# A change to a kernel

A Trainium2 kernel in Tile. Each change is traced through the code before it is run; then its result is given, and at the end why.

## The inputs

From the reference program:

~~~python
D_MODEL = 1024
BATCH = 1
SEQ = 128
DEPTH = 1
DEC_BATCH = 1
DEC_SEQ = 1024
PAST_LEN = 128
GRID_W = 64
POOL_GROUPS = 4
POOL_GROUP_WIDTH = 128
POOL_WIDTH = POOL_GROUPS * POOL_GROUP_WIDTH
POOL_WINDOWS = (2, 4, 8, 16)
LRU_WIDTH = D_MODEL
LRU_HEADS = 16
LRU_HEAD_DIM = LRU_WIDTH // LRU_HEADS
CONV_WIDTH = 4
CONV_LEFT = 2
LRU_C = 8.0
N_EXPERTS = 16
EXPERT_FF = 2048
CAPACITY_FACTOR = 2
N_MOD = 6
IN_WIDTH = POOL_WIDTH + LRU_WIDTH + 2 * D_MODEL
EPS = 1e-6
kernel_name = 'hybrid_pool_rglru_ecmoe_diffusion_step'
_drawn_inputs = setup_inputs
def setup_inputs(seed: int = 0) -> dict:
    key = jax.random.key(seed)
    ks = jax.random.split(key, 32)
    f32 = jnp.float32
    D, P, R, H, Dh, E, F = D_MODEL, POOL_WIDTH, LRU_WIDTH, LRU_HEADS, LRU_HEAD_DIM, N_EXPERTS, EXPERT_FF
    def nrm(k, shape, s):
        return jax.random.normal(k, shape, f32) * s
    a0 = jax.random.uniform(ks[19], (DEPTH, 2, R), f32, 0.9, 0.999)
    return {
        'x_prompt': nrm(ks[0], (BATCH, SEQ, D), 1.0),
        'x_sample': nrm(ks[1], (DEC_BATCH, DEC_SEQ, D), 1.0),
        'state_lru': nrm(ks[2], (DEC_BATCH, DEPTH, 2, R), 0.5),
        'c': nrm(ks[3], (DEC_BATCH, D), 1.0),
        'c_ctx': nrm(ks[4], (D,), 1.0),
        'norm1_g': 1.0 + nrm(ks[5], (DEPTH, D), 0.02),
        'norm2_g': 1.0 + nrm(ks[6], (DEPTH, D), 0.02),
        'final_g': 1.0 + nrm(ks[7], (D,), 0.02),
        'w_mod': nrm(ks[8], (DEPTH, D, N_MOD * D), 0.5 * D ** -0.5),
        'b_mod': nrm(ks[9], (DEPTH, N_MOD * D), 0.02),
        'w_in': nrm(ks[10], (DEPTH, D, IN_WIDTH), D ** -0.5),
        'pool_w': nrm(ks[11], (DEPTH, POOL_GROUPS, POOL_GROUP_WIDTH, POOL_GROUP_WIDTH), POOL_GROUP_WIDTH ** -0.5),
        'pool_scale': 1.0 + nrm(ks[12], (DEPTH, P), 0.02),
        'conv_w': nrm(ks[13], (DEPTH, CONV_WIDTH, R), CONV_WIDTH ** -0.5),
        'conv_b': nrm(ks[14], (DEPTH, R), 0.02),
        'lru_wr': nrm(ks[15], (DEPTH, 2, H, Dh, Dh), Dh ** -0.5),
        'lru_br': nrm(ks[16], (DEPTH, 2, R), 0.02),
        'lru_wi': nrm(ks[17], (DEPTH, 2, H, Dh, Dh), Dh ** -0.5),
        'lru_bi': nrm(ks[18], (DEPTH, 2, R), 0.02),
        'lru_lambda': jnp.log(a0) - jnp.log1p(-a0),
        'w_br_pool': nrm(ks[20], (DEPTH, P, D), P ** -0.5),
        'w_br_lru': nrm(ks[21], (DEPTH, R, D), R ** -0.5),
        'w_out': nrm(ks[22], (DEPTH, D, D), D ** -0.5),
        'router_w': nrm(ks[23], (DEPTH, D, E), D ** -0.5),
        'exp_w1': nrm(ks[24], (DEPTH, E, D, F), D ** -0.5),
        'exp_w3': nrm(ks[25], (DEPTH, E, D, F), D ** -0.5),
        'exp_w2': nrm(ks[26], (DEPTH, E, F, D), F ** -0.5),
    }
def setup_inputs(seed=0):
    import zlib
    import numpy as np
    out = dict(_drawn_inputs(seed))
    spreads = {}
    factors = {'state_lru': 6.698,
     'norm1_g': 3.91,
     'norm2_g': 8.0,
     'final_g': 7.812,
     'pool_scale': 8.0,
     'lru_br': 8.0,
     'lru_bi': 7.358,
     'conv_b': 3.486}
    for name, (base, spread) in spreads.items():
        noise = np.random.default_rng([zlib.crc32(name.encode()), seed]).standard_normal(out[name].shape)
        drawn = base * np.exp(spread * noise) if base else spread * noise
        out[name] = jnp.asarray(drawn.astype(out[name].dtype))
    for name, factor in factors.items():
        out[name] = (out[name] * factor).astype(out[name].dtype)
    return out
~~~

## The kernel

This version passes the check below. Parts that the changes do not touch are left out, as marked.

~~~python
from contextlib import ExitStack
import concourse.bass as bass
import concourse.tile as tile
from concourse import mybir
from concourse._compat import with_exitstack
from concourse.masks import make_identity
F32 = mybir.dt.float32
F32R = mybir.dt.float32r
BF16 = mybir.dt.bfloat16
I32 = mybir.dt.int32
U32 = mybir.dt.uint32
AF = mybir.ActivationFunctionType
OP = mybir.AluOpType
# ... lines 14 to 16 left out
P = 128
D = 1024
KD = D // P
SP = 128
SL = 1024
T = SP + SL
NT = T // P
CH = 384
NCH = T // CH
PW = 512
KP = PW // P
E = 16
# ... lines 29 to 32 left out
S = CAP + PCAP
EPS = 1e-6
LW = 1161
LT = 1158
# ... lines 37 to 40 left out
def hybrid_step_kernel(ctx: ExitStack, tc: tile.TileContext, x_prompt, x_sample, state_lru, c, c_ctx,
# ... lines 42 to 45 left out
    V, A, G, PE, SY = nc.vector, nc.scalar, nc.gpsimd, nc.tensor, nc.sync
    def x_rows(i):
        return x_prompt[0] if i == 0 else x_sample[0, (i - 1) * P:i * P, :]
    const = ctx.enter_context(tc.tile_pool(name="const", bufs=1))
    dram = ctx.enter_context(tc.tile_pool(name="dram", bufs=1, space=DRAM))
    tpp = ctx.enter_context(tc.tile_pool(name="tpp", bufs=2, space=PSUM))
    ctx.enter_context(tc.manual_schedule())
    def tp_tile():
        return tpp.tile([P, 512], F32, name="tp")
    yh_d = dram.tile([KD, P, T], F32R, name="yh_d")
    yl_d = dram.tile([KD, P, T], F32R, name="yl_d")
    m_d = dram.tile([KD, P, T], F32, name="m_d")
    g2_d = dram.tile([KD, P, T], F32, name="g2_d")
    rows_d = dram.tile([8, D], F32, name="rows_d")
    hn_d = dram.tile([T, D], F32, name="hn_d")
    x3_d = dram.tile([SL, D], F32, name="x3_d")
    wstk = ExitStack()
    wp = wstk.enter_context(tc.tile_pool(name="wp", bufs=4, side="right"))
    p1 = ExitStack()
# ... lines 65 to 70 stand in the diff
        return bass.AP(tensor=ap.tensor, offset=ap.offset, ap=[[P, n], [1, P]])
    IA, ofs = {}, 0
    for nm, ap, n in (("c", c, 8), ("ctx", c_ctx, 8), ("n1", norm1_g, 8), ("n2", norm2_g, 8),
# ... lines 74 to 90 stand in the diff
        return col_a[:, IA[nm] + j:IA[nm] + j + 1]
    def cb(nm, j):
        return col_b[:, IB[nm] + j:IB[nm] + j + 1]
    lamc = col_a[:, IA["lam"]:IA["lam"] + 16]
    nk = const.tile([P, 16], F32, name="nk")
    pk = const.tile([P, 16], F32, name="pk")
    l_a = ini.tile([P, 16], F32, name="l_a")
    l_e = ini.tile([P, 16], F32, name="l_e")
    l_z = ini.tile([P, 16], F32, name="l_z")
    l_q = ini.tile([P, 16], F32, name="l_q")
    def softplus():
        A.activation(l_a, lamc, AF.Abs)
        A.activation(l_e, l_a, AF.Exp, scale=-1.0)
        V.tensor_scalar(l_z, l_e, 2.0, None, op0=OP.add)
        V.reciprocal(l_z, l_z)
        V.tensor_tensor(l_z, l_e, l_z, op=OP.mult)
        V.tensor_tensor(l_q, l_z, l_z, op=OP.mult)
        V.tensor_scalar(l_a, l_q, 1.0 / 17.0, 1.0 / 15.0, op0=OP.mult, op1=OP.add)
        for n in (13, 11, 9, 7, 5, 3, 1):
            V.tensor_tensor(l_a, l_a, l_q, op=OP.mult)
            V.tensor_scalar(l_a, l_a, 1.0 / n, None, op0=OP.add)
        V.tensor_tensor(l_a, l_a, l_z, op=OP.mult)
        V.tensor_scalar(l_e, lamc, -1.0, 0.0, op0=OP.mult, op1=OP.max)
        V.scalar_tensor_tensor(l_a, l_a, 2.0, l_e, op0=OP.mult, op1=OP.add)
        V.tensor_scalar(pk, l_a, 8.0, None, op0=OP.mult)
        V.tensor_scalar(nk, l_a, -8.0, None, op0=OP.mult)
    def rms(ss, tag, n):
# ... lines 118 to 120 left out
        def go(s, which=(0, 1)):
# ... lines 122 to 127 left out
            V.tensor_tensor(q[:, s], q[:, s], v[:, s], op=OP.mult)
            V.tensor_tensor(q[:, s], q[:, s], r[:, s], op=OP.add)
            V.tensor_scalar(q[:, s], q[:, s], 0.5, None, op0=OP.mult)
            V.reciprocal(r[:, s], q[:, s])
        return r, go
    modc = const.tile([P, 3, 2, 16], F32, name="modc")
    s1 = const.tile([P, 2, KD], F32, name="s1")
    modcol = const.tile([P, 8, KD], F32, name="modcol")
    st_c = const.tile([P, 2, KD], F32, name="st_c")
    ss1 = const.tile([P, NT], F32, name="ss1")
    ss2 = const.tile([P, NT], F32, name="ss2")
    ss3 = const.tile([P, NT], F32, name="ss3")
    rs1, go1 = rms(ss1, "a", NT)
    rs2, go2 = rms(ss2, "b", NT)
    rs3, go3 = rms(ss3, "c", NT)
    pa = ExitStack()
# ... lines 144 to 161 stand in the diff
        PE.matmul(out, whi, xlo, start=False, stop=False)
        PE.matmul(out, wlo, xhi, start=False, stop=last)
    hn_hi = big.tile([P, KD, T], F32R, name="hn_hi", tag="H1")
    hn_lo = big.tile([P, KD, T], F32R, name="hn_lo", tag="H2")
    wm = w_mod[0]
    pmod = ExitStack()
    mrp = pmod.enter_context(tc.tile_pool(name="mrp", bufs=1, side="right"))
    def mod_cols(g, a0, na, mrow):
        t = tp_tile()
        for a in range(na):
            PE.transpose(t[:, 4 * a:4 * a + 4], mrow[:, a * P:(a + 1) * P], ident[:4, :4])
        tv = t[:, :4 * na].rearrange("p (a r) -> p a r", r=4)
        bm = col_b[:, IB["bm"] + g * 16 + a0:IB["bm"] + g * 16 + a0 + na]
        mtmp = mrp.tile([P, na, 2], F32, name="mtmp", bufs=2)
        V.tensor_tensor(mtmp, tv[:, :, 0:2], bm[:, :, None].to_broadcast([P, na, 2]), op=OP.add)
        V.tensor_tensor(modc[:, g, :, a0:a0 + na].rearrange("p z a -> p a z"), tv[:, :, 2:4], mtmp, op=OP.add)
# ... lines 178 to 198 stand in the diff
            need.append((i, w[:, c0:c0 + P], KP if kind == "bp" else KD, P))
    raws, spl = {}, {}
    issued = [0]
# ... lines 202 to 209 stand in the diff
    def do_split(n):
# ... lines 211 to 219 stand in the diff
        for k in range(kt):
            mm3(a3[:, ch, :CH], hi[:, k, :], lo[:, k, :], xh[:, k, cs], xl[:, k, cs], k == 0, k == kt - 1)
            if hook is not None:
                hook(k)
    def dense(w, kt, xh, xl):
        a3 = acc_tile()
        for ch in range(NCH):
            dense_chunk(a3, w, kt, xh, xl, ch)
# ... lines 228 to 246 stand in the diff
    tpb = tp_tile()
    PE.transpose(tpb[:, :n_b], par_b[:n_b], ident[:n_b, :n_b])
    V.tensor_copy(col_b[:, :n_b], tpb[:, :n_b])
# ... lines 250 to 346 stand in the diff
    sgp = psg.enter_context(tc.tile_pool(name="sgp", bufs=2))
    lw = ExitStack()
    lp = lw.enter_context(tc.tile_pool(name="lp", bufs=1))
    vpad = lp.tile([P, LW], F32, name="vpad")
    for a, b in ((0, 2), (LL, LL + 2), (1156, LW)):
        G.memset(vpad[:, a:b], 0.0)
    graw = lp.tile([P, 4, P], F32, name="graw")
    G.memset(graw, 0.0)
    LR = {}
    def load_gates(j):
        for m, w in enumerate((lru_wr, lru_wi)):
            for h in range(2):
                SY.dma_start(graw[h * 64:(h + 1) * 64, 2 * m:2 * m + 2, h * 64:(h + 1) * 64],
                             w[0, :, 2 * j + h].rearrange("z d e -> d z e"))
    def v_evac(a3):
        A.copy(vpad[:, 2:2 + SP], a3[:, 0, :SP])
        A.copy(vpad[:, 132:132 + 256], a3[:, 0, SP:CH])
        A.copy(vpad[:, 388:388 + 768].rearrange("p (a b) -> p a b", a=2), a3[:, 1:3, :CH])
    def conv(j):
        vc = lp.tile([P, LT], F32, name="vc", bufs=2)
        V.tensor_scalar(vc, vpad[:, 2:2 + LT], ca("cw", 16 + j), ca("cb", j), op0=OP.mult, op1=OP.add)
        for k, o in ((0, 0), (1, 1), (3, 3)):
            V.scalar_tensor_tensor(vc, vpad[:, o:o + LT], ca("cw", 8 * k + j), vc, op0=OP.mult, op1=OP.add)
        vhi = lp.tile([P, LT], F32R, name="vhi")
        vlo = lp.tile([P, LT], F32R, name="vlo")
        V.tensor_copy(vhi, vc)
        G.tensor_tensor(vlo, vc, vhi.bitcast(F32), op=OP.subtract)
        ghi = lp.tile([P, 4, P], F32R, name="ghi")
        glo = lp.tile([P, 4, P], F32R, name="glo")
        V.tensor_copy(ghi, graw)
        V.tensor_tensor(glo, graw, ghi.bitcast(F32), op=OP.subtract)
        if j + 1 < KD:
            load_gates(j + 1)
        LR[j] = (vc, vhi, vlo, ghi, glo)
    def gates(j):
        vc, vhi, vlo, ghi, glo = LR[j]
        gt = []
        for m in range(4):
            a3 = acc_tile()
            for ch in range(3):
                cs = slice(ch * 386, (ch + 1) * 386)
                mm3(a3[:, ch, :386], ghi[:, m, :], glo[:, m, :], vhi[:, cs], vlo[:, cs], True, True)
            r = lp.tile([P, LT], F32, name="gate", bufs=5)
# ... lines 390 to 395 stand in the diff
            A.activation(t, gt[z], AF.Tanh, scale=pk[:, 8 * z + j:8 * z + j + 1])
            tt.append(t)
        for z in range(2):
            A.activation(gt[z], gt[z], AF.Exp, scale=nk[:, 8 * z + j:8 * z + j + 1])
            q = lp.tile([P, LT], F32, name="lq", bufs=1)
            A.activation(q, gt[z], AF.Square)
            V.scalar_tensor_tensor(tt[z], q, 1.0, tt[z], op0=OP.add, op1=OP.mult)
        for z in range(2):
            G.tensor_tensor(gt[2 + z], gt[2 + z], vc, op=OP.mult)
        for z in range(2):
            A.activation(tt[z], tt[z], AF.Sqrt)
            V.tensor_tensor(gt[2 + z], gt[2 + z], tt[z], op=OP.mult)
        LR[j] = (gt, tt)
    def scans(j):
        gt, tt = LR.pop(j)
        for z in range(2):
            for n, (a, b) in enumerate(((0, SP), (LL, LL + SL))):
                init = 0.0 if n == 0 else cb("state", 8 * z + j)
                o, aa, uu = (t[:, a:b] for t in (tt[z], gt[z], gt[2 + z]))
                if z:
                    o, aa, uu = o[:, ::-1], aa[:, ::-1], uu[:, ::-1]
                V.tensor_tensor_scan(o, aa, uu, init, op0=OP.mult, op1=OP.add)
        V.tensor_copy(st_c[:, 0, j:j + 1], tt[0][:, SP - 1:SP])
        V.tensor_copy(st_c[:, 1, j:j + 1], tt[1][:, 0:1])
        yh = lp.tile([P, T], F32R, name="yh", tag="lq", bufs=1)
        yl = lp.tile([P, T], F32R, name="yl", tag="gate", bufs=5)
        for a, b, o in ((0, SP, 0), (LL, LL + SL, SP)):
            n = b - a
            V.tensor_tensor(tt[0][:, a:b], tt[0][:, a:b], tt[1][:, a:b], op=OP.add)
            V.tensor_copy(yh[:, o:o + n], tt[0][:, a:b])
            G.tensor_tensor(yl[:, o:o + n], tt[0][:, a:b], yh[:, o:o + n].bitcast(F32), op=OP.subtract)
        G.dma_start(yh_d[j], yh)
        G.dma_start(yl_d[j], yl)
# ... lines 429 to 432 left out
    PADT = PADL + 144
    pool_sb = {}
    def pool_setup():
        dp = pdp.enter_context(tc.tile_pool(name="dp", bufs=1, reuse_waits="tile"))
        pool_sb["dp"] = dp
        yp = dp.tile([P, 2, KP, T], F32R, name="yp", tag="D")
        pool_sb["yh"], pool_sb["yl"] = yp[:, 0], yp[:, 1]
        pp = pool_sb["pool"] = ppk.enter_context(tc.tile_pool(name="pp", bufs=1, reuse_waits="tile"))
        pool_sb["pad"] = ppad = pp.tile([P, PADT], F32, name="ppad")
# ... lines 442 to 447 stand in the diff
                for q in range(w // 2):
# ... lines 449 to 460 stand in the diff
        pro = ppad[:, PADL + 8:PADL + 8 + SP]
        A.copy(pro, a3[:, 0, :SP])
        A.copy(lat[:, 0:4], a3[:, 0, SP:CH].rearrange("p (r c) -> p r c", c=GW))
        for q in range(2):
            A.copy(lat[:, 4 + 6 * q:10 + 6 * q], a3[:, 1 + q, :CH].rearrange("p (r c) -> p r c", c=GW))
        cur, a, b = ppad, 0, PADT
        bufs = [pp.tile([P, PADT], F32, name=f"pw{i}") for i in range(2)]
        for n in range(g + 1):
            nx = bufs[n % 2]
            l, r = (1, 0) if n == 0 else (1 << (n - 1), 1 << (n - 1))
            V.tensor_tensor(nx[:, a + l:b - r], cur[:, a:b - r - l], cur[:, a + l + r:b], op=OP.add)
            cur, a, b = nx, a + l, b - r
        pl = bufs[(g + 1) % 2][:, :T]
        cl = cur[:, :PADL].rearrange("p (r c) -> p r c", c=80)[:, :, 8:8 + GW]
        cp = cur[:, PADL + 8:PADL + 8 + SP]
        pll = pl[:, SP:].rearrange("p (r c) -> p r c", c=GW)
        icb = pool_sb["icl"][:, g, None, :].to_broadcast([P, 16, GW])
        V.tensor_tensor(pll, cl, icb, op=OP.mult)
# ... lines 479 to 484 stand in the diff
        V.tensor_tensor(plo, pl, ph.bitcast(F32), op=OP.subtract)
        pool_sb[g] = (pl, ph, plo)
    def pool_mm(g):
        pl, ph, plo = pool_sb[g]
        a3 = acc_tile()
        for ch in range(NCH):
            cs = slice(ch * CH, (ch + 1) * CH)
            mm3(a3[:, ch, :CH], pool_sb["pwh"][:, g, :], pool_sb["pwl"][:, g, :], ph[:, cs], plo[:, cs], True, True)
        A.activation(pl.rearrange("p (a b) -> p a b", a=3), a3[:, :, :CH], AF.Copy, scale=cb("ps", g))
        V.tensor_copy(pool_sb["yh"][:, g, :], pl)
        G.tensor_tensor(pool_sb["yl"][:, g, :], pl, pool_sb["yh"][:, g, :].bitcast(F32), op=OP.subtract)
    mod_ps = {}
    def mod_block(q, h, w):
        t = mod_ps.setdefault(q, tp_tile() if h == 0 else None)
        hi, lo = w
        for k in range(4):
            kk = 4 * h + k
            PE.matmul(t[:, :256], cond[:, kk, :], hi[:, k, :], start=kk == 0, stop=False)
            PE.matmul(t[:, :256], cond[:, kk, :], lo[:, k, :], start=False, stop=kk == KD - 1)
        if h:
            mrow = mrp.tile([4, 256], F32, name="mrow", bufs=2)
            A.copy(mrow, t[:4, :256])
            later.append([5, lambda: mod_cols(1 + q // 8, 2 * (q % 8), 2, mrow)])
    def mod_rows():
        for z in range(2):
            V.tensor_copy(modcol[:, z, :], modc[:, 1, z, :8])
            V.scalar_tensor_tensor(modcol[:, 2 + z, :], modc[:, 2, z, :8], 1.0, col_a[:, IA["n2"]:IA["n2"] + KD],
# ... lines 512 to 522 stand in the diff
        return g
    g1s = {}
    late = []
# ... lines 526 to 542 stand in the diff
            d[0] -= 1
            if d[0] <= 0:
# ... lines 545 to 560 stand in the diff
            a3 = dense(w, KP, pool_sb["yh"], pool_sb["yl"])
        elif kind == "bl":
            a3 = acc_tile()
            hi, lo = w
            for ch in range(NCH):
                cs = slice(ch * CH, (ch + 1) * CH)
                for k in range(KD):
                    PE.matmul(a3[:, ch, :CH], hi[:, k, :], y_hi[:, k, cs], start=k == 0, stop=False)
                    PE.matmul(a3[:, ch, :CH], lo[:, k, :], y_hi[:, k, cs], start=False, stop=False)
            for ch in range(NCH):
                cs = slice(ch * CH, (ch + 1) * CH)
                for k in range(KD):
                    PE.matmul(a3[:, ch, :CH], hi[:, k, :], y_lo[:, k, cs], start=False, stop=k == KD - 1)
        else:
            a3 = dense(w, KD, hn_hi, hn_lo)
        for f in late:
            f()
# ... lines 578 to 603 stand in the diff
            G.dma_start(m_d[j], g1s.pop(j))
        else:
            g = sgp.tile([P, T], F32, name="sg")
            m = sgp.tile([P, T], F32, name="sg")
            G.dma_start(g, g2_d[j])
# ... lines 609 to 622 stand in the diff
    pw = ExitStack()
    acc2 = pw.enter_context(tc.tile_pool(name="acc2", bufs=6, space=PSUM))
# ... lines 625 to 642 stand in the diff
    x2p = route.tile([P, D], F32, name="x2p")
    lg = route.tile([P, NT, E], F32, name="lg")
    pgv = route.tile([P, 2], F32, name="pgv")
    pgf = route.tile([P, 2], F32, name="pgf")
    pgi = route.tile([P, 2], I32, name="pgi")
    lgv = route.tile([P, E], F32, name="lgv")
    lgi = route.tile([P, E], I32, name="lgi")
    lgn = route.tile([P, E], I32, name="lgn")
    mx = route.tile([P, NT], F32, name="mx")
# ... lines 652 to 654 left out
    G.iota(iof, pattern=[[1, P]], base=1, channel_multiplier=0, allow_small_or_imprecise_dtypes=True)
    sp = ctx.enter_context(tc.tile_pool(name="sp", bufs=1, side="right"))
# ... lines 657 to 661 left out
    gt = sp.tile([P, 8, E], BF16, name="gt")
    eq = sp.tile([P, 8, E], BF16, name="eq")
    sta = sp.tile([P, 8, E], F32, name="sta")
    stb = sp.tile([P, 8, E], F32, name="stb")
    for n in range(15):
        for j in range(4):
            G.memset(bits[:, n, j:j + 1], j << (28 - 2 * n))
    G.memset(th, 0.0)
    G.memset(met, 1.0)
    prk = ExitStack()
# ... lines 672 to 696 stand in the diff
        ps = acc2.tile([P, 512], F32, name="a2")
        ts = slice(i * P, (i + 1) * P)
        for k in range(KD):
            mm3_t(ps, mg_hi[:, k, ts], mg_lo[:, k, ts], wo_hi[:, k, hs], wo_lo[:, k, hs], k == 0, k == KD - 1)
            for f in mid if k == 3 else ():
                f()
        tmp = tk.tile([P, 512], F32, name="tmp", bufs=1)
        V.tensor_tensor(tmp, ps, g1r[z][:, hs], op=OP.mult)
        (G if z else V).tensor_tensor(x2s[i][:, hs], x2s[i][:, hs], tmp, op=OP.add)
    def mm3_t(out, xhi, xlo, whi, wlo, first, last):
        PE.matmul(out, xhi, whi, start=first, stop=False)
        PE.matmul(out, xlo, whi, start=False, stop=False)
        PE.matmul(out, xhi, wlo, start=False, stop=last)
# ... lines 710 to 716 left out
        A.activation(hns[i], x2s[i], AF.Square, accum_out=ss2[:, i:i + 1])
# ... lines 718 to 721 left out
        V.tensor_tensor(hn, hn, mrows[z][1], op=OP.add)
# ... lines 723 to 749 left out
        V.tensor_reduce(m, l, axis=AX.X, op=OP.max)
# ... lines 751 to 754 left out
        V.tensor_reduce(m, l, axis=AX.X, op=OP.add)
# ... lines 756 to 762 left out
    G.iota(iop, pattern=[[0, 1]], base=1, channel_multiplier=1, allow_small_or_imprecise_dtypes=True)
    V.tensor_scalar(tri, iof, iop, None, op0=OP.is_lt)
    upto = route.tile([P, P], BF16, name="upto")
    V.tensor_scalar(upto, iof, iop, None, op0=OP.is_ge)
# ... lines 767 to 778 left out
    def first_rank(i, a, b, c):
# ... lines 780 to 785 left out
        if a <= i < b:
            s = slice(i * P, (i + 1) * P)
            V.scalar_tensor_tensor(beat[:, s], arow[:, s], m, tri, op0=OP.is_equal, op1=OP.mult,
                                   accum_out=wins[:, i, 3:4])
# ... lines 790 to 836 left out
        for n, src in enumerate((pval, pixf)):
# ... lines 838 to 845 left out
        V.tensor_scalar(pgf, pgf, 1.0, None, op0=OP.add)
    later = []
# ... lines 848 to 907 left out
    raw, hl = {}, {}
    def load_chunk(n):
        if n < NC:
            r = ew.tile([P, 8, 256], F32, name="raw", bufs=RB)
# ... lines 912 to 915 left out
            hl[n] = (ew.tile([P, 8, 256], F32R, name="hi", bufs=HB), ew.tile([P, 8, 256], BF16, name="lo", bufs=HB))
            A.copy(hl[n][0], raw[n])
    def split_lo(n, m=6):
        if 0 <= n < NC:
            hi, lo = hl[n]
# ... lines 921 to 935 left out
    def x_fetch(src, idx, tag="xg"):
        xg = ew.tile([P, D], F32, name="xg", tag=tag, bufs=2 if tag == "rows" else 1)
        G.indirect_dma_start(out=xg, out_offset=None, in_=src,
                             in_offset=bass.IndirectOffsetOnAxis(ap=idx, axis=0))
# ... lines 940 to 958 left out
    V.tensor_reduce(rank, wins, axis=AX.X, op=OP.add)
    V.tensor_scalar(rank, rank, 1.0, None, op0=OP.add)
# ... lines 961 to 970 left out
    ep = pe.enter_context(tc.tile_pool(name="ep", bufs=1, reuse_waits="tile"))
# ... lines 972 to 990 left out
        V.tensor_tensor(gt, l8, tb, op=OP.is_gt)
        V.tensor_tensor(eq, l8, tb, op=OP.is_equal)
# ... lines 993 to 1004 left out
        V.scalar_tensor_tensor(stb, stb, float(CAP), stb, op0=OP.is_le, op1=OP.mult)
        V.tensor_tensor(slo, sta, stb, op=OP.add)
# ... lines 1007 to 1025 left out
    def x_parts(xf, eng=G):
# ... lines 1027 to 1033 left out
    def products(ws, x2, xb, first, last, step=None):
        for a, w, k0 in ws:
            for r in range(2):
                for k in range(8):
                    kk = k0 + k
# ... lines 1039 to 1042 left out
        for a, w, k0 in ws:
            for r in range(2):
                for k in range(8):
                    kk = k0 + k
# ... lines 1047 to 1061 left out
        G.indirect_dma_start(out=x3_d[:, :], out_offset=bass.IndirectOffsetOnAxis(ap=lgi[:, e:e + 1], axis=0),
                             in_=rows, in_offset=None, compute_op=OP.add)
    def finish_prompt(g):
# ... lines 1065 to 1070 left out
        for h in range(2):
            hs = slice(h * 512, (h + 1) * 512)
# ... lines 1073 to 1077 left out
        for h in range(2):
            hs = slice(h * 512, (h + 1) * 512)
# ... lines 1080 to 1090 left out
    for e in range(E):
# ... lines 1092 to 1095 left out
        for fb in range(4):
            hs = []
# ... lines 1098 to 1127 left out
            hf = ep.tile([P, 4, 2 * S], F32R, name=f"hh{fb}")
# ... lines 1129 to 1172 left out
    A.dma_start(fg, bass.AP(tensor=final_g.tensor, offset=final_g.offset, ap=[[0, P], [1, D]]))
# ... lines 1174 to 1178 left out
            x3s[i] = ew.tile([P, 8, 256], F32, name="raw", bufs=RB).rearrange("p a b -> p (a b)")[:, :D]
# ... lines 1180 to 1182 left out
            os[i] = ew.tile([P, 8, 256], F32R, name="hi", bufs=HB).rearrange("p a b -> p (a b)")[:, :D].bitcast(F32)
# ... lines 1184 to 1199 left out
def kernel(**inputs):
# ... lines 1201 to 1207 left out
    for name in _INS:
        a = _np.ascontiguousarray(inputs[name])
        arrays[f"in_{name}_dram"] = a
        args.append(nc.dram_tensor(f"in_{name}_dram", a.shape, _mybir.dt.from_np(a.dtype), kind="ExternalInput").ap())
    for i, (shape, dtype) in enumerate(_OUTS):
        dt = _mybir.dt.from_np(_np.dtype(dtype))
        args.append(nc.dram_tensor(f"out_{i}_dram", shape, dt, kind="ExternalOutput").ap())
# ... lines 1215 to 1218 left out
~~~

## The check

Each version is built for the chip and then run in the instruction-level simulator with its race detector on. The run must end, and the outputs must be finite and agree with the reference within bounds. A version can fail by a data race, a semaphore race, a deadlock, NaN or inf, wrong values, a read of memory that it has not written, or a refusal by the build. The simulator fills memory that was never written with NaN and refuses most reads of bytes that still belong to an earlier tile. Tile gives a tile its slot at its first write; tiles of one tag take their slots in the order in which the code first writes them, while other ready work may be reordered; a deadlock over slots is found when the kernel is built.

## Change 1, to the kernel above

~~~diff
--- before.py
+++ after.py
@@ -65,6 +65,8 @@
     big = p1.enter_context(tc.tile_pool(name="big", bufs=1))
     pst = ExitStack()
     ini = pst.enter_context(tc.tile_pool(name="ini", bufs=1))
+    ident = const.tile([P, P], F32, name="ident")
+    make_identity(nc, ident)
     par_a = ini.tile([P, P], F32, name="par_a")
     par_b = ini.tile([P, P], F32, name="par_b")
     def flat(ap, n):
@@ -74,17 +76,15 @@
                                      ("cw", conv_w, 32), ("cb", conv_b, 8), ("br", lru_br, 16),
                                      ("bi", lru_bi, 16), ("lam", lru_lambda, 16)):
         IA[nm] = ofs
-        A.dma_start(par_a[ofs:ofs + n], flat(ap, n))
+        (A if nm in ("c", "ctx", "n1", "n2") else G).dma_start(par_a[ofs:ofs + n], flat(ap, n))
         ofs += n
     n_a = ofs
     IB, ofs = {}, 0
     for nm, ap, n in (("state", state_lru, 16), ("bm", b_mod, 48), ("ps", pool_scale, 4)):
         IB[nm] = ofs
-        A.dma_start(par_b[ofs:ofs + n], flat(ap, n))
+        G.dma_start(par_b[ofs:ofs + n], flat(ap, n))
         ofs += n
     n_b = ofs
-    ident = const.tile([P, P], F32, name="ident")
-    make_identity(nc, ident)
     col_a = const.tile([P, P], F32, name="col_a")
     col_b = const.tile([P, P], F32, name="col_b")
     def ca(nm, j):
@@ -144,18 +144,19 @@
     acc = pa.enter_context(tc.tile_pool(name="acc", bufs=2, space=PSUM))
     def acc_tile():
         return acc.tile([P, 3, 512], F32, name="a3")
-    def split(raw):
-        hi = wp.tile([P, 1024], F32R, name="hi")
-        lo = wp.tile([P, 1024], F32R, name="lo")
+    def split(raw, to=None, eng=V):
+        hi, lo = to if to else [wp.tile([P, 1024], F32R, name=n) for n in ("hi", "lo")]
         sh = list(raw.shape[1:])
         h, l = hi, lo
         if len(sh) == 2:
             h = hi[:, :sh[0] * sh[1]].rearrange("p (a b) -> p a b", a=sh[0])
             l = lo[:, :sh[0] * sh[1]].rearrange("p (a b) -> p a b", a=sh[0])
         A.copy(h, raw)
-        V.tensor_tensor(l, raw, h.bitcast(F32), op=OP.subtract)
+        eng.tensor_tensor(l, raw, h.bitcast(F32), op=OP.subtract)
         return h, l
-    def raw_tile():
+    def raw_tile(i=None):
+        if i is not None and i < HEAD and i % 6 < 3:
+            return xsp.tile([P, 1024], F32, name="araw", bufs=3)
         return wp.tile([P, 1024], F32, name="raw", bufs=3)
     def mm3(out, whi, wlo, xhi, xlo, first, last):
         PE.matmul(out, whi, xhi, start=first, stop=False)
@@ -178,21 +179,29 @@
     seq = []
     for j in range(8):
         seq += [("v", j), ("g2", j)]
-    seq += [("g1", 0), ("p", 0), ("p", 1), ("p", 2), ("p", 3), ("g1", 1), ("bp", 0), ("bp", 1)]
-    for j in range(2, 8):
+    seq.insert(-1, ("g1", 0))
+    seq += [("p", 0), ("p", 1), ("p", 2), ("p", 3), ("g1", 1), ("bp", 0), ("bp", 1)]
+    for j in range(2, 6):
         seq += [("g1", j), ("bp", j)]
+    seq += [("g1", 6), ("g1", 7), ("bp", 6), ("bp", 7)]
     full = [("v", 0), ("v", 1), ("g2", 0), ("g2", 1)]
     for n, jb in enumerate(seq[4:]):
         full.append(jb)
         if n < 32:
             full.append(("m", n))
-    seq = full + [("bl", j) for j in range(8)]
+    head = [("a", n) for n in range(8)] + [("v", 0), ("v", 1)] + [("a", n) for n in range(8, 16)]
+    seq = head + full[2:] + [("bl", j) for j in range(8)]
+    HEAD, AR = len(head), 6
     first = {"v": 512, "p": 0, "g1": 1536, "g2": 2560, "bp": 0, "bl": 0}
     need = []
     for i, (kind, j) in enumerate(seq):
         if kind == "m":
             q, h = divmod(j, 2)
             need.append((i, wm[h * 512:(h + 1) * 512, 2048 + q * 256:2048 + (q + 1) * 256], 4, 256))
+        elif kind == "a":
+            g, k = divmod(j, 8)
+            need.append((i, wm[k * P:(k + 1) * P, :2 * D].rearrange("p (z f) -> p z f", z=2)
+                         [:, :, g * 512:(g + 1) * 512], 2, 512))
         else:
             w = w_br_pool[0] if kind == "bp" else w_br_lru[0] if kind == "bl" else w_in[0]
             c0 = first[kind] + j * P
@@ -202,8 +211,8 @@
     def issue(n):
         while issued[0] < min(n, len(need)):
             i, w, kt, nc_ = need[issued[0]]
-            v = raw_tile()[:, :kt * nc_].rearrange("p (k f) -> p k f", k=kt)
-            SY.dma_start(v, w.rearrange("(k p) f -> p k f", p=P))
+            v = raw_tile(i)[:, :kt * nc_].rearrange("p (k f) -> p k f", k=kt)
+            SY.dma_start(v, w if seq[i][0] == "a" else w.rearrange("(k p) f -> p k f", p=P))
             raws[i] = v
             issued[0] += 1
     done_split = [0]
@@ -211,9 +220,13 @@
         while done_split[0] < min(n, len(seq)):
             i = done_split[0]
             issue(i + 1)
-            spl[seq[i]] = split(raws.pop(i))
+            if i < 8 and i % 2:
+                spl[seq[i]] = raws.pop(i)
+            else:
+                spl[seq[i]] = split(raws.pop(i), vsp[seq[i][1]] if seq[i] in head[8:10] else None,
+                                    G if seq[i][0] == "a" and i % 2 else V)
             done_split[0] += 1
-            issue(i + 3)
+            issue(i + (AR if i + AR < HEAD else 3))
     def dense_chunk(a3, w, kt, xh, xl, ch, hook=None):
         hi, lo = w
         cs = slice(ch * CH, (ch + 1) * CH)
@@ -228,19 +241,28 @@
         return a3
     p0 = ExitStack()
     xsp = p0.enter_context(tc.tile_pool(name="xsp", bufs=1))
-    xs = xsp.tile([P, NT, D], F32, name="xs")
+    xs = xsp.tile([P, NT + 3, D], F32, name="xs")
     junk = xsp.tile([P, D], F32, name="junk")
-    wraw = []
-    def load_wm(q):
-        r = xsp.tile([P, 1024], F32, name="wraw", bufs=7)
-        SY.dma_start(r, wm[(q // 2) * P:(q // 2 + 1) * P, (q % 2) * 1024:(q % 2 + 1) * 1024])
-        wraw.append(r)
-    def load_x(i):
-        SY.dma_start(xs[:, i, :], x_rows(i))
-    for q in range(7):
-        load_wm(q)
-    mp = [acc_tile(), acc_tile()]
-    wsp = [split(wraw[q]) for q in range(2)]
+    vsp = [[xsp.tile([P, 1024], F32R, name=f"v{n}{j}") for n in ("h", "l")] for j in range(2)]
+    for i in range(NT):
+        SY.dma_start(xs[:, i + 3, :], x_rows(i))
+    issue(AR)
+    def sq1(g):
+        for i in range(3 * g, 3 * g + 3):
+            A.activation(junk, xs[:, i + 3, :], AF.Square, accum_out=ss1[:, i:i + 1])
+    def norm1(g):
+        for i in range(3 * g, 3 * g + 3):
+            V.tensor_scalar(xs[:, i + 3, :], xs[:, i + 3, :], rs1[:, i:i + 1], None, op0=OP.mult)
+    zer = ini.tile([P, P], F32, name="zer")
+    G.memset(zer, 0.0)
+    cond = mrp.tile([P, KD, P], F32R, name="cond")
+    for k in range(KD):
+        V.tensor_copy(cond[:, k, :], zer)
+    sq1(0)
+    sq1(1)
+    go1(slice(0, 6))
+    norm1(0)
+    norm1(1)
     tpa = tp_tile()
     PE.transpose(tpa[:, :n_a], par_a[:n_a], ident[:n_a, :n_a])
     A.copy(col_a[:, :n_a], tpa[:, :n_a])
@@ -250,97 +272,114 @@
     sil = mrp.tile([P, 2, KD], F32, name="sil")
     A.activation(sil[:, 0, :], col_a[:, IA["ctx"]:IA["ctx"] + KD], AF.Silu)
     A.activation(sil[:, 1, :], col_a[:, IA["c"]:IA["c"] + KD], AF.Silu)
-    zer = ini.tile([P, P], F32, name="zer")
-    G.memset(zer, 0.0)
-    cond = mrp.tile([P, KD, P], F32R, name="cond")
-    for k in range(KD):
-        V.tensor_copy(cond[:, k, :], zer)
+    sil4 = mrp.tile([P, KD, 4], F32, name="sil4")
+    G.memset(sil4, 0.0)
     for z in range(2):
         V.tensor_copy(cond[:, :, z], sil[:, z, :])
+        V.tensor_copy(sil4[:, :, z], sil[:, z, :])
     for z in range(2):
         V.tensor_tensor(cond[:, :, 2 + z], sil[:, z, :], cond[:, :, z].bitcast(F32), op=OP.subtract)
-    def sq1(g):
-        for i in range(3 * g, 3 * g + 3):
-            A.activation(junk, xs[:, i, :], AF.Square, accum_out=ss1[:, i:i + 1])
-    def norm1(g):
-        go1(slice(3 * g, 3 * g + 3))
-        for i in range(3 * g, 3 * g + 3):
-            V.tensor_scalar(xs[:, i, :], xs[:, i, :], rs1[:, i:i + 1], None, op0=OP.mult)
-    for q in range(2 * KD):
-        k, h = divmod(q, 2)
-        hi, lo = wsp[q] if q < 2 else split(wraw[q])
-        if q + 7 < 2 * KD:
-            load_wm(q + 7)
-        if q == 1:
-            for i in range(3):
-                load_x(i)
-        if q == 10:
-            sq1(0)
-        if q == 13:
-            norm1(0)
-        for n in range(2):
-            ch = 2 * h + n
-            o = mp[ch // 3][:, ch % 3, :]
-            PE.matmul(o, cond[:, k, :], hi[:, n * 512:(n + 1) * 512], start=k == 0, stop=False)
-            PE.matmul(o, cond[:, k, :], lo[:, n * 512:(n + 1) * 512], start=False, stop=k == KD - 1)
-        if q == 9:
-            issue(2)
-            for i in range(3, NT):
-                load_x(i)
-    def hn_cols(ch, k):
-        cs = slice(ch * CH, (ch + 1) * CH)
+    xv = xs[:, :NT].rearrange("p i d -> p (i d)").rearrange("p (g k t) -> p k g t", g=3, k=KD)
+    def x_cols1(g, h):
+        t = acc_tile()
+        for i in range(3):
+            for k in range(4):
+                kk = 4 * h + k
+                PE.transpose(t[:, i, k * P:(k + 1) * P], xs[:, 3 * g + 3 + i, kk * P:(kk + 1) * P], ident)
+        o = xv[:, 4 * h:4 * h + 4, g].rearrange("p k (i t) -> p i k t", i=3)
+        v = t.rearrange("p i (k t) -> p i k t", k=4)
+        if h:
+            A.copy(o, v)
+        else:
+            V.tensor_copy(o, v)
+    def hn_cols(k):
+        for x, z in ((xv[:, k, 0, :SP], 0), (xv[:, k, 0, SP:], 1), (xv[:, k, 1:], 1)):
+            V.tensor_scalar(x, x, s1[:, z, k:k + 1], modc[:, 0, z, k:k + 1], op0=OP.mult, op1=OP.add)
+        A.copy(hn_hi[:, k, :].rearrange("p (g t) -> p g t", g=3), xv[:, k])
+    def hn_low(k):
+        (G if k % 4 == 3 else V).tensor_tensor(
+            hn_lo[:, k, :].rearrange("p (g t) -> p g t", g=3), xv[:, k],
+            hn_hi[:, k, :].bitcast(F32).rearrange("p (g t) -> p g t", g=3), op=OP.subtract)
+    mps = {}
+    def mod_first(g, k):
+        if k == 0:
+            mps[g] = [tp_tile(), tp_tile()]
+        w = spl.pop(("a", 8 * g + k))
+        if g == 0 and k % 2:
+            for z in range(2):
+                PE.matmul(mps[g][z][:4], sil4[:, k, :], w[:, z, :], start=False, stop=k == KD - 1)
+            return
+        hi, lo = w
+        for w in (hi, lo):
+            for z in range(2):
+                PE.matmul(mps[g][z][:4], cond[:, k, :4], w[:, z, :], start=w is hi and k == 0, stop=w is lo and k == KD - 1)
+    def mod_second(g):
+        mrow = xsp.tile([P, D], F32, name="mrow1", tag="junk")[:4].rearrange("p (z f) -> p z f", z=2)
+        A.copy(mrow[:, 0, :], mps[g][0][:4])
+        V.tensor_copy(mrow[:, 1, :], mps[g][1][:4])
         t = tp_tile()
-        for q in range(3):
-            PE.transpose(t[:, q * P:(q + 1) * P], xs[:, 3 * ch + q, k * P:(k + 1) * P], ident)
-        f = xsp.tile([P, CH], F32, name="hf", bufs=2)
-        for a, b, z in ([(0, SP, 0), (SP, CH, 1)] if ch == 0 else [(0, CH, 1)]):
-            sc, bi = s1[:, z, k:k + 1], modc[:, 0, z, k:k + 1]
-            if k % 3:
-                A.activation(f[:, a:b], t[:, a:b], AF.Identity, bias=bi, scale=sc)
-            else:
-                V.tensor_scalar(f[:, a:b], t[:, a:b], sc, bi, op0=OP.mult, op1=OP.add)
-        if k % 3:
-            V.tensor_copy(hn_hi[:, k, cs], f)
-        else:
-            A.copy(hn_hi[:, k, cs], f)
-        (G if k % 3 == 2 else V).tensor_tensor(hn_lo[:, k, cs], f, hn_hi[:, k, cs].bitcast(F32), op=OP.subtract)
-    mrow = xsp.tile([4, 2048], F32, name="mrow")
-    for n in range(4):
-        src = mp[n // 3][:4, n % 3, :]
-        if n % 2:
-            V.tensor_copy(mrow[:, n * 512:(n + 1) * 512], src)
-        else:
-            A.copy(mrow[:, n * 512:(n + 1) * 512], src)
-    mod_cols(0, 0, 16, mrow)
-    for z in range(2):
-        V.scalar_tensor_tensor(s1[:, z, :], modc[:, 0, z, 8:], 1.0, col_a[:, IA["n1"]:IA["n1"] + KD],
-                               op0=OP.add, op1=OP.mult)
+        for a in range(8):
+            PE.transpose(t[:, 4 * a:4 * a + 4], mrow[:, a // 4, (a % 4) * P:(a % 4 + 1) * P], ident[:4, :4])
+        tv = t[:, :32].rearrange("p (b a r) -> p b a r", b=2, r=4)
+        for b in range(2):
+            bm = col_b[:, IB["bm"] + 8 * b + 4 * g:IB["bm"] + 8 * b + 4 * g + 4]
+            mtmp = mrp.tile([P, 4, 2], F32, name="mtmp1", bufs=2)
+            V.tensor_tensor(mtmp, tv[:, b, :, 0:2], bm[:, :, None].to_broadcast([P, 4, 2]), op=OP.add)
+            V.tensor_tensor(modc[:, 0, :, 8 * b + 4 * g:8 * b + 4 * g + 4].rearrange("p z a -> p a z"),
+                            tv[:, b, :, 2:4], mtmp, op=OP.add)
+        for z in range(2):
+            V.scalar_tensor_tensor(s1[:, z, 4 * g:4 * g + 4], modc[:, 0, z, 8 + 4 * g:12 + 4 * g], 1.0,
+                                   col_a[:, IA["n1"] + 4 * g:IA["n1"] + 4 * g + 4], op0=OP.add, op1=OP.mult)
+    def dense_v(j, k):
+        hi, lo = spl["v", j]
+        for ch in range(NCH):
+            cs = slice(ch * CH, (ch + 1) * CH)
+            mm3(va[j][:, ch, :CH], hi[:, k, :], lo[:, k, :], hn_hi[:, k, cs], hn_lo[:, k, cs], k == 0, k == KD - 1)
+    sq1(2)
+    go1(slice(6, 9))
+    x_cols1(0, 0)
+    x_cols1(0, 1)
     do_split(2)
+    norm1(2)
+    x_cols1(1, 0)
+    x_cols1(1, 1)
+    do_split(4)
+    mod_first(0, 0)
+    mod_first(0, 1)
+    x_cols1(2, 0)
+    x_cols1(2, 1)
+    for k in range(2, KD):
+        do_split(min(2 * k + 1, 9))
+        mod_first(0, k)
+    mod_second(0)
+    va = [acc_tile(), acc_tile()]
+    hn_cols(0)
+    hn_cols(1)
+    hn_low(0)
+    do_split(10)
+    done = 0
     for k in range(KD):
-        hn_cols(0, k)
-        if k == 2:
-            sq1(1)
+        if k == 3:
+            mod_second(1)
+            hn_cols(4)
+        elif k != 2 and k + 2 < KD:
+            hn_cols(k + 2)
+        if k == 3:
+            hn_cols(5)
+        if k + 1 < KD:
+            hn_low(k + 1)
+        m = (2, 5, 8)[min(k, 2)]
+        do_split(10 + m)
+        for j in range(2):
+            dense_v(j, k)
+        while done < m:
+            mod_first(1, done)
+            done += 1
         if k == 5:
-            norm1(1)
-    va = [acc_tile(), acc_tile()]
-    def dense_v(j, ch, hook=None):
-        dense_chunk(va[j], spl["v", j], KD, hn_hi, hn_lo, ch, hook)
-    def hook1(k):
-        hn_cols(1, k)
-        if k == 2:
-            sq1(2)
-        if k == 5:
-            norm1(2)
-    dense_v(0, 0, hook1)
-    dense_v(1, 0)
-    dense_v(0, 1, lambda k: hn_cols(2, k))
-    do_split(4)
-    dense_v(1, 1)
-    dense_v(0, 2)
-    dense_v(1, 2)
+            softplus()
+    do_split(HEAD + 2)
     spl.pop(("v", 0))
     spl.pop(("v", 1))
-    softplus()
     p0.close()
     pst.close()
     psg = ExitStack()
@@ -390,6 +429,9 @@
             A.activation(r.rearrange("p (a b) -> p a b", a=3), a3[:, :, :386], AF.Sigmoid,
                          bias=ca("br" if m < 2 else "bi", 8 * (m % 2) + j))
             gt.append(r)
+        LR[j] = (vc, gt)
+    def gates_rest(j):
+        vc, gt = LR[j]
         tt = []
         for z in range(2):
             t = lp.tile([P, LT], F32, name="lt", bufs=2)
@@ -442,6 +484,8 @@
         G.memset(ppad, 0.0)
         pool_sb["icl"] = icl = pp.tile([P, 4, GW], F32, name="icl")
         pool_sb["icp"] = icp = pp.tile([P, 4, P], F32, name="icp")
+        pwr = pp.tile([P, 4, P], F32, name="pwr", tag="ph")
+        SY.dma_start(pwr, pool_w[0].rearrange("g c d -> c g d"))
         for g, w in enumerate(WINDOWS):
             for t, n in ((icl, GW), (icp, P)):
                 G.memset(t[:, g, :], 1.0 / w)
@@ -449,12 +493,9 @@
                     G.memset(t[:, g, q:q + 1], 1.0 / (q + w // 2))
                 for q in range(n - w // 2 + 1, n):
                     G.memset(t[:, g, q:q + 1], 1.0 / (n - q + w // 2))
-        pwr = pp.tile([P, 4, P], F32, name="pwr", tag="ph")
-        G.dma_start(pwr, pool_w[0].rearrange("g c d -> c g d"))
-        pool_sb["pwh"] = pwh = pp.tile([P, 4, P], F32R, name="pwh")
-        pool_sb["pwl"] = pwl = pp.tile([P, 4, P], F32R, name="pwl")
-        V.tensor_copy(pwh, pwr)
-        V.tensor_tensor(pwl, pwr, pwh.bitcast(F32), op=OP.subtract)
+        pool_sb["pwr"] = pwr
+        pool_sb["pwh"] = pp.tile([P, 4, P], F32R, name="pwh")
+        pool_sb["pwl"] = pp.tile([P, 4, P], F32R, name="pwl")
     def pool_evac(g, a3):
         pp, ppad = pool_sb["pool"], pool_sb["pad"]
         lat = ppad[:, :PADL].rearrange("p (r c) -> p r c", c=80)[:, :, 8:8 + GW]
@@ -479,6 +520,10 @@
         V.tensor_tensor(pll, pll, lat, op=OP.subtract)
         V.tensor_tensor(pl[:, :SP], cp, pool_sb["icp"][:, g, :], op=OP.mult)
         V.tensor_tensor(pl[:, :SP], pl[:, :SP], pro, op=OP.subtract)
+        if g == 0:
+            pwr, pwh, pwl = (pool_sb[n] for n in ("pwr", "pwh", "pwl"))
+            V.tensor_copy(pwh, pwr)
+            V.tensor_tensor(pwl, pwr, pwh.bitcast(F32), op=OP.subtract)
         ph = pp.tile([P, T], F32R, name="ph", tag="ph")
         plo = pp.tile([P, T], F32R, name="plo")
         V.tensor_copy(ph, pl)
@@ -512,11 +557,19 @@
                                    op0=OP.add, op1=OP.mult)
             V.tensor_copy(modcol[:, 4 + z, :], modc[:, 1, z, 8:])
             V.tensor_copy(modcol[:, 6 + z, :], modc[:, 2, z, 8:])
+        later.append([2, mod_rows_out])
+    def mod_rows_out():
         t = tp_tile()
         PE.transpose(t[:64, :P], modcol.rearrange("p a b -> p (a b)"), ident)
         mr = mrp.tile([64, P], F32, name="mr", bufs=1)
         A.copy(mr, t[:64, :P])
         SY.dma_start(rows_d.rearrange("r (j q) -> (r j) q", q=P), mr)
+    def states():
+        t = tp_tile()
+        PE.transpose(t[:16, :P], st_c.rearrange("p a b -> p (a b)"), ident)
+        sto = mrp.tile([64, P], F32, name="mr", bufs=1)[:16]
+        A.copy(sto, t[:16, :P])
+        SY.dma_start(new_state.rearrange("a b z (j q) -> (a b z j) q", q=P), sto)
     def gate_evac(a3):
         g = sgp.tile([P, T], F32, name="sg")
         A.activation(g.rearrange("p (a b) -> p a b", a=3), a3[:, :, :CH], AF.Sigmoid)
@@ -526,17 +579,21 @@
     later = []
     load_gates(0)
     v_evac(va[0])
+    conv(0)
     for j in range(2):
-        do_split(5 + j)
-        conv(j)
-        if j:
-            scans(0)
+        do_split(HEAD + 1 + j)
         a3 = dense(spl.pop(("g2", j)), KD, hn_hi, hn_lo)
+        if j == 0:
+            v_evac(va[1])
         A.dma_start(g2_d[j], gate_evac(a3))
         if j == 0:
-            v_evac(va[1])
-        gates(j)
-    for i in range(4, len(seq)):
+            gates(0)
+            conv(1)
+            do_split(HEAD + 4)
+            gates_rest(0)
+        else:
+            scans(0)
+    for i in range(HEAD + 2, len(seq)):
         kind, j = seq[i]
         do_split(i + 4)
         for d in list(later):
@@ -545,16 +602,13 @@
                 d[1]()
                 later.remove(d)
         if kind == "bl" and j == 0:
-            y_lo = big.tile([P, KD, T], F32R, name="y_lo", tag="H1")
-            for ch in range(NCH):
-                cs = slice(ch * CH, (ch + 1) * CH)
-                G.dma_start(y_lo[:, :, cs], yl_d[:, :, cs].rearrange("k p t -> p k t"))
             mg_hi = pool_sb["dp"].tile([P, KD, T], F32R, name="mg_hi", tag="D")
             mg_lo = big.tile([P, KD, T], F32R, name="mg_lo", tag="H2")
         if kind == "m":
             mod_block(j // 2, j % 2, spl.pop((kind, j)))
             if j == 31:
-                later.append([6, mod_rows])
+                later.append([4, mod_rows])
+                later.append([5, states])
             continue
         w = spl.pop((kind, j))
         if kind == "bp":
@@ -578,26 +632,39 @@
         late = []
         if kind == "v":
             v_evac(a3)
+            gates(j - 1)
             conv(j)
-            scans(j - 1)
+            do_split(i + 5)
+            gates_rest(j - 1)
         elif kind == "p":
             pool_evac(j, a3)
             late.append(lambda j=j: pool_mm(j))
         elif kind == "g1":
             g1s[j] = gate_evac(a3)
             if j == 0:
-                scans(KD - 1)
-                lw.close()
-                pool_setup()
+                scans(KD - 2)
+                gates(KD - 1)
+                do_split(i + 5)
+                gates_rest(KD - 1)
             if j == 3:
                 ppk.close()
                 yhp = pyh.enter_context(tc.tile_pool(name="yhp", bufs=1, reuse_waits="tile"))
                 y_hi = yhp.tile([P, KD, T], F32R, name="y_hi")
                 for k in range(KD):
                     G.dma_start(y_hi[:, k, :], yh_d[k])
+            if j == KD - 1:
+                y_lo = big.tile([P, KD, T], F32R, name="y_lo", tag="H1")
+                for ch in range(NCH):
+                    cs = slice(ch * CH, (ch + 1) * CH)
+                    G.dma_start(y_lo[:, :, cs], yl_d[:, :, cs].rearrange("k p t -> p k t"))
         elif kind == "g2":
             A.dma_start(g2_d[j], gate_evac(a3))
-            gates(j)
+            if j < KD - 1:
+                scans(j - 1)
+            else:
+                scans(j)
+                lw.close()
+                pool_setup()
         elif kind == "bp":
             gv = g1s[j].rearrange("p (a b) -> p a b", a=3)
             V.tensor_tensor(gv, gv, a3[:, :, :CH], op=OP.mult)
@@ -609,14 +676,17 @@
             G.dma_start(m, m_d[j])
             gv = g.rearrange("p (a b) -> p a b", a=3)
             V.tensor_tensor(gv, gv, a3[:, :, :CH], op=OP.mult)
-            V.tensor_tensor(g, g, m, op=OP.add)
-            A.copy(mg_hi[:, j, :], g)
-            V.tensor_tensor(mg_lo[:, j, :], g, mg_hi[:, j, :].bitcast(F32), op=OP.subtract)
-    t = tp_tile()
-    PE.transpose(t[:16, :P], st_c.rearrange("p a b -> p (a b)"), ident)
-    sto = sgp.tile([P, T], F32, name="sg")[:16, :P]
-    A.copy(sto, t[:16, :P])
-    SY.dma_start(new_state.rearrange("a b z (j q) -> (a b z j) q", q=P), sto)
+            def merged(n, g=g, m=m, j=j):
+                if n == 0:
+                    V.tensor_tensor(g, g, m, op=OP.add)
+                    A.copy(mg_hi[:, j, :], g)
+                else:
+                    V.tensor_tensor(mg_lo[:, j, :], g, mg_hi[:, j, :].bitcast(F32), op=OP.subtract)
+            if j < KD - 1:
+                merged(0)
+                merged(1)
+    def row(r):
+        return bass.AP(tensor=rows_d.tensor, offset=rows_d.offset + r * D, ap=[[0, P], [1, D]])
     pyh.close()
     pa.close()
     wop = pyh.enter_context(tc.tile_pool(name="wop", bufs=1, reuse_waits="tile"))
@@ -625,18 +695,30 @@
     wo_hi = wop.tile([P, KD, D], F32R, name="wo_hi")
     wo_lo = big.tile([P, KD, D], F32R, name="wo_lo", tag="H1")
     wos = []
-    for k in range(4):
-        wos.append(raw_tile())
-        SY.dma_start(wos[k], w_out[0, k * P:(k + 1) * P, :])
-    for k in range(KD):
-        for h in range(2):
-            hs = slice(h * 512, (h + 1) * 512)
-            A.copy(wo_hi[:, k, hs], wos[k][:, hs])
-            (G if k % 4 == 3 else V).tensor_tensor(wo_lo[:, k, hs], wos[k][:, hs], wo_hi[:, k, hs].bitcast(F32),
-                                                   op=OP.subtract)
-        if k + 4 < KD:
-            wos.append(raw_tile())
-            SY.dma_start(wos[k + 4], w_out[0, (k + 4) * P:(k + 5) * P, :])
+    def load_wo(n):
+        h, q = divmod(n, 4)
+        wos.append(raw_tile().rearrange("p (k f) -> p k f", k=2))
+        SY.dma_start(wos[n], w_out[0, 2 * q * P:2 * (q + 1) * P, h * 512:(h + 1) * 512]
+                     .rearrange("(k p) f -> p k f", p=P))
+    for n in range(3):
+        load_wo(n)
+    g1r, mrows = {1: wop.tile([P, D], F32, name="g1r1")}, {}
+    G.dma_start(g1r[1], row(1))
+    x2s = {}
+    for i in (1, 2):
+        x2s[i] = sgp.tile([P, T], F32, name="sg")[:, :D]
+        G.dma_start(x2s[i], x_rows(i))
+    for n in range(8):
+        if n in (1, 2):
+            merged(n - 1)
+        h, q = divmod(n, 4)
+        for k in range(2):
+            hi = wo_hi[:, 2 * q + k, h * 512:(h + 1) * 512]
+            A.copy(hi, wos[n][:, k])
+            (G if (n, k) in ((1, 1), (3, 1), (5, 1), (7, 1)) else V).tensor_tensor(
+                wo_lo[:, 2 * q + k, h * 512:(h + 1) * 512], wos[n][:, k], hi.bitcast(F32), op=OP.subtract)
+        if n + 3 < 8:
+            load_wo(n + 3)
     pmod.close()
     wstk.close()
     route = ctx.enter_context(tc.tile_pool(name="route", bufs=1, side="right"))
@@ -672,25 +754,20 @@
     rk = prk.enter_context(tc.tile_pool(name="rk", bufs=1, side="right", reuse_waits="tile"))
     ptk = ExitStack()
     tk = ptk.enter_context(tc.tile_pool(name="tk", bufs=2, side="right", reuse_waits="tile"))
-    def row(r):
-        return bass.AP(tensor=rows_d.tensor, offset=rows_d.offset + r * D, ap=[[0, P], [1, D]])
     rw = tk.tile([P, KD, E], F32, name="rw", bufs=1)
     SY.dma_start(rw, router_w[0].rearrange("(k p) e -> p k e", p=P))
-    g1r, mrows = {}, {}
     def load_mrows(z):
         mrows[z] = [tk.tile([P, D], F32, name=n, bufs=1) for n in ("s2r", "t2r")]
         for n in range(2):
             SY.dma_start(mrows[z][n], row(2 + 2 * n + z))
-    for z in (1, 0):
-        g1r[z] = tk.tile([P, D], F32, name=f"g1r{z}", bufs=1)
-        SY.dma_start(g1r[z], row(z))
     load_mrows(1)
-    x2s = {}
+    g1r[0] = tk.tile([P, D], F32, name="g1r0", bufs=1)
+    SY.dma_start(g1r[0], row(0))
     SY.dma_start(x2p, x_rows(0))
     def project(i, h, mid=()):
         z = 1 if i else 0
         hs = slice(h * 512, (h + 1) * 512)
-        if h == 0:
+        if h == 0 and i not in x2s:
             x2s[i] = x2p if i == 0 else sgp.tile([P, T], F32, name="sg")[:, :D]
             if i:
                 SY.dma_start(x2s[i], x_rows(i))
~~~

### Trace

1. Hunks in order.
 - `ident` and `make_identity` move ahead of the parameter loads. Some `par_a` loads and all `par_b` loads move to the G queue.
 - `split` gains `to` and `eng`. `raw_tile(i)` may take tag `araw` (3 slots, `xsp`).
 - `seq` gets a head of 18 jobs: a0..7, v0, v1, a8..15. `do_split` leaves odd a-pieces below 8 raw.
 - `xs` grows to 12 rows. `v{n}{j}` tiles replace `wraw`, and `cond` is built earlier.
 - `sil4`, `xv`, `x_cols1`, `mod_first` and `mod_second` are new. `hn_cols` works in place, and `mrow1` shares tag `junk`.
 - `gates` is divided into `gates` and `gates_rest`. The pool weight split moves into `pool_evac(0)`.
 - `mod_rows` is divided. `mod_rows_out` and `states` are new delayed jobs, and the delay of `mod_rows` goes from 6 to 4.
 - The main loop's order of gates, conv and scans changes. `y_lo` loads at g1 7, and `merged` is delayed for j = 7.
 - `wo` loads by column halves. `g1r[1]` and two `x2s` rows are prefetched.

2. Parameters: `make_identity` writes `ident` before the transposes of `par_a` and `par_b`. The loads keep their rows, and Tile carries their waits. This closes.

3. Raw slots. `issue(6)` puts jobs 0-2 in `araw` and 3-5 in `raw`. After job 2, job 7's DMA may need the slot of piece 1, which `mod_first(0, 1)` reads later in the code. Does that close a cycle? That matmul needs only piece 1, loaded earlier, and `sil4`. Nothing before it on PE needs DMA 7. Job 9 can likewise wait on `mod_first(0, 3)`, and job 13 on `mod_first(0, 7)`; neither matmul needs the later DMA. There is no cycle. The `hi`/`lo` slots take jobs 0, 2, 4, 6, then 10..13. Job 14 waits for `mod_first(1, 0)`, emitted at k = 0, before `do_split(15)` at k = 1.

4. First modulation matmuls. At g = 0, k = 0, `start=w is hi and k == 0` opens each bank. Odd k adds `sil4[:, k, :]` times raw fp32, with columns 2-3 zeroed by `G.memset(sil4, 0.0)`. At k = 7, `stop` is set on the odd path. For g = 1 all eight pieces are split. The two z outputs are separate PSUM tiles. `mod_second` then takes a third `tp` tile after its two copies free the others, which is consistent with two slots.

5. `xv` overlap. Group g is written to flat columns 3072g..3072g+3071, that is `xs` rows 3g..3g+2, while its sources are rows 3g+3..3g+5. Group 1's writes land on group 0's sources, which both `x_cols1(0, h)` calls read earlier; tracked accesses order them. Group 2 reads rows 9-11 of 12. `hn_cols(0..3)` run after `mod_second(0)`, and 4..7 after `mod_second(1)` at k = 3. Each `s1` column is therefore written before its read.

6. Space at the widest point. `xsp`: 49152 + 4096 + 16384 + 12288 = 81920. `big`: 73728. `wp`: 11 × 4096 = 45056. `mrp`: 4096 + 64 + 128 + 64 + 64 + 2048 + 512 = 6976. `ini`: 1792. The visible `const` tiles give about 2624. The sum is 212096, against about 208 KiB usable. The `rms` tiles are left out; three 64-byte tiles for each of three calls would make 212672. The printed lines show no overflow.

7. Gates and scans. `conv(0)`, `gates(0)`, `conv(1)`, `gates_rest(0)`, `scans(0)`. At v2 come `gates(1)`, `conv(2)`, `gates_rest(1)`; at g2 2 comes `scans(1)`. At g1 0 come `scans(6)`, `gates(7)`, `gates_rest(7)`; at g2 7 comes `scans(7)`. Each `LR` entry is the tuple its reader expects: five items, then `(vc, gt)`, then `(gt, tt)`. Four `gate` tiles plus `yl` fit five slots, since `scans(j)` precedes `gates(j+1)`.

8. Delayed jobs. Is every column of `modc` written before `mod_rows` reads it? The loop does `d[0] -= 1` and `if d[0] <= 0:` once per job, before the job itself. At job ("m", 31), call its index i0, `mod_block(15, 1, ...)` runs with h = 1 and appends `[5, lambda: mod_cols(1 + q // 8, 2 * (q % 8), 2, mrow)]`. With q = 15 this is `mod_cols(2, 14, 2, ...)`, which writes `modc[:, 2, :, 14:16]`. The caller then appends `[4, mod_rows]` and `[5, states]`.

9. Ticks: at i0+1 the counters are 4 and 3; at i0+2, 3 and 2; at i0+3, 2 and 1; at i0+4, 1 and 0. So `mod_rows` is emitted at i0+4 and the last `mod_cols` at i0+5. In `mod_rows`, `V.tensor_copy(modcol[:, 6 + z, :], modc[:, 2, z, 8:])` reads columns 8..15, and 14 and 15 have no writer yet. Could an earlier `mod_cols` have filled them? q = 14 writes 12:14; it was queued at ("m", 29), four jobs earlier, and runs at i0+1. `mod_second` writes only `modc[:, 0]`. No printed line fills 14:16 sooner. With the old delay of 6 the read followed at i0+6.

10. Could Tile's tracking repair this? It orders accesses by the traced program. A read traced before the write becomes a write-after-read, so the order is fixed the wrong way round. Both copies run on V, and the late `mod_cols` adds come after them. `modc` lies in `const`, the bottom pool held for the whole kernel, so those bytes carry no earlier data.

11. Remaining places. `mod_rows_out` is queued two ticks later and only spreads the bad columns into `rows_d` rows 6 and 7. `y_lo` under tag `H1` is written at g1 7, after the last `hn_hi` reader: the later bp jobs read the pool outputs. The `wo` halves cover q = 0..3 with two k blocks each, all 8 blocks for both h. `merged(0)` and `merged(1)` for j = 7 run at n = 1 and 2, before `project`.

12. Weighing: the slot waits of step 3 and the space of step 6 close on what is printed. The early `mod_rows` is certain on every schedule, because trace order itself places the read before the only write. The copy should read 16 bytes per partition (two columns for each z) that nothing has written. Those hold the simulator's NaN fill, so NaN would follow into the second gate rows if the read itself were let through. The forecast is a failure as a read of unwritten memory.

Verdict before the run: it reads memory that it has not written, or goes out of bounds (chance of passing: 4 in 100).

### Result

The version read memory that it had not written, or went out of bounds.

~~~text
RuntimeError: Attempt to read data for sbuf tensor modc_108 (id: 17) accessed memory that's partially uninitialized
~~~

## Trying a fix

Steps 8 to 10 found it: `modc_108` is `modc`, and the partially uninitialized part is columns 14 and 15. The change's `[4, mod_rows]` reads them before the last `mod_cols`, queued with 5, writes them. A delay of 5 suffices, since `later` keeps that `mod_cols` ahead of `mod_rows`.

~~~diff
--- before.py
+++ after.py
@@ -608,5 +608,5 @@
             mod_block(j // 2, j % 2, spl.pop((kind, j)))
             if j == 31:
-                later.append([4, mod_rows])
+                later.append([5, mod_rows])
                 later.append([5, states])
             continue
~~~

At i0+5 the loop runs `mod_cols(2, 14, 2, ...)`, then `mod_rows`, then `states`, so every column of `modc` is written before it is read. `mod_rows_out` follows at i0+7, before job bl 7 at i0+8 and before `row(1)` is read. No tile or space total is added. The main risk is a fault in the later `wo` loads, `x2s` prefetch or delayed `merged`, which the stopped run may not have reached. A pass is more likely than not. Chance of passing: 80 in 100.

The patched version passed the check.

The patched version passed, so the unwritten read is gone, and the later `wo`, `x2s` and `merged` lines ran with it; none of those hunks was tested alone, and the patched version was not run on a chip. The patch cures the fault. It gives up one job of the change's earlier start: `mod_rows` falls due at i0+5 instead of i0+4, and `mod_rows_out` at i0+7. No other printed place needs mending.

## Why change 1 failed

The deciding rule comes from the code: `later` is one countdown list, jobs that fall due together run in list order, and that order is the traced order. Before the change the delay of 6 put `mod_rows` one job after the last `mod_cols`.

A chip would be harmed too (not run): the read and the late add are both on VectorE, whose queue the Trainium skill's PSUM page gives as strict FIFO. Stale bytes would therefore reach `rows_d` rows 6 and 7.

The trace in hindsight. Steps 8 to 10 decided it, and they hold. The early read and its 16 unwritten bytes per partition, 2 columns × 2 z × 4 bytes, recount as step 12 has them. Step 9 also holds that no other printed line fills columns 14:16 sooner. Step 1 is loose on one name: the raw pieces that `wraw` held now land in `araw` and `raw`, while the `v{n}{j}` tiles hold the split weights of jobs v0 and v1; nothing in the forecast rests on it. The space sum in step 6 rested on the left-out `rms` tiles; the error arose at a read, so the build had not refused the version for space. The first result did not test the work after that read, such as `merged`. The patched version keeps those lines and passed.

To carry over. When a delayed job's countdown is shortened in a list processed once per iteration, compare its due iteration and list position with those of every queued job that writes what it reads.
